# A change to a kernel

A Trainium2 kernel in Tile. Each change is traced through the code before it is run; then its result is given, and at the end why.

## The inputs

From the reference program:

~~~python
D_MODEL = 2048
BATCH = 1
SEQ = 256
DEPTH = 2
DIFF_HEADS = 8
DIFF_HEAD_DIM = 64
DIFF_WIDTH = DIFF_HEADS * 2 * DIFF_HEAD_DIM
PARTIAL_ROPE_DIM = DIFF_HEAD_DIM // 4
MLA_HEADS = 8
MLA_Q_RANK = 512
MLA_KV_RANK = 256
MLA_NOPE_DIM = 128
MLA_ROPE_DIM = 64
MLA_V_DIM = 128
MLA_WIDTH = MLA_HEADS * MLA_V_DIM
IN_SIZES = (DIFF_WIDTH, DIFF_WIDTH, DIFF_WIDTH, MLA_Q_RANK, MLA_KV_RANK, MLA_ROPE_DIM, D_MODEL, D_MODEL)
IN_COLS = 3 * DIFF_WIDTH + MLA_Q_RANK + MLA_KV_RANK + MLA_ROPE_DIM + 2 * D_MODEL
D_FF = -((-8 * D_MODEL) // (3 * 256)) * 256
PLE_DIM = 256
ROPE_THETA = 500000.0
Q_BLOCK = 128
NORM_EPS = 1e-6
SUBLN_EPS = 1e-5
kernel_name = 'hybrid_diffattn_mla_gated_encoder'
_drawn_inputs = setup_inputs
def setup_inputs(seed: int = 0) -> dict:
    key = jax.random.key(seed)
    ks = iter(jax.random.split(key, 32))
    f32 = jnp.float32
    def w(shape, fan_in):
        return jax.random.normal(next(ks), shape, f32) * (fan_in ** -0.5)
    def gain(shape):
        return 1.0 + 0.02 * jax.random.normal(next(ks), shape, f32)
    x = jax.random.normal(next(ks), (BATCH, SEQ, D_MODEL), f32)
    p = jax.random.normal(next(ks), (DEPTH, BATCH, SEQ, PLE_DIM), f32)
    offsets = jax.random.randint(next(ks), (BATCH, 1), 0, SEQ, dtype=jnp.int32)
    positions = jnp.arange(SEQ, dtype=jnp.int32)[None, :] + offsets
    return {
        'x': x,
        'p': p,
        'positions': positions,
        'g_mix': gain((DEPTH, D_MODEL)),
        'w_in': w((DEPTH, D_MODEL, IN_COLS), D_MODEL),
        'lambda_q1': 0.1 * jax.random.normal(next(ks), (DEPTH, DIFF_HEAD_DIM), f32),
        'lambda_k1': 0.1 * jax.random.normal(next(ks), (DEPTH, DIFF_HEAD_DIM), f32),
        'lambda_q2': 0.1 * jax.random.normal(next(ks), (DEPTH, DIFF_HEAD_DIM), f32),
        'lambda_k2': 0.1 * jax.random.normal(next(ks), (DEPTH, DIFF_HEAD_DIM), f32),
        'g_subln': gain((DEPTH, 2 * DIFF_HEAD_DIM)),
        'g_q_latent': gain((DEPTH, MLA_Q_RANK)),
        'w_q_up': w((DEPTH, MLA_Q_RANK, MLA_HEADS * (MLA_NOPE_DIM + MLA_ROPE_DIM)), MLA_Q_RANK),
        'g_kv_latent': gain((DEPTH, MLA_KV_RANK)),
        'w_kv_up': w((DEPTH, MLA_KV_RANK, MLA_HEADS * (MLA_NOPE_DIM + MLA_V_DIM)), MLA_KV_RANK),
        'w_branch_diff': w((DEPTH, DIFF_WIDTH, D_MODEL), DIFF_WIDTH),
        'w_branch_mla': w((DEPTH, MLA_WIDTH, D_MODEL), MLA_WIDTH),
        'w_out': w((DEPTH, D_MODEL, D_MODEL), D_MODEL),
        'g_ffn': gain((DEPTH, D_MODEL)),
        'w_gate_up': w((DEPTH, D_MODEL, 2 * D_FF), D_MODEL),
        'w_down': w((DEPTH, D_FF, D_MODEL), D_FF),
        'w_ple_in': w((DEPTH, PLE_DIM, D_MODEL), PLE_DIM),
        'g_ple': gain((DEPTH, D_MODEL)),
        'w_ple_gate': w((DEPTH, D_MODEL, D_MODEL), D_MODEL),
        'g_final': gain((D_MODEL,)),
    }
def setup_inputs(seed=0):
    import zlib
    import numpy as np
    out = dict(_drawn_inputs(seed))
    spreads = {}
    factors = {'g_mix': 3.196,
     'g_subln': 5.048,
     'g_q_latent': 8.0,
     'g_kv_latent': 8.0,
     'g_ffn': 3.364,
     'g_ple': 153.422,
     'g_final': 23.891}
    for name, (base, spread) in spreads.items():
        noise = np.random.default_rng([zlib.crc32(name.encode()), seed]).standard_normal(out[name].shape)
        drawn = base * np.exp(spread * noise) if base else spread * noise
        out[name] = jnp.asarray(drawn.astype(out[name].dtype))
    for name, factor in factors.items():
        out[name] = (out[name] * factor).astype(out[name].dtype)
    return out
~~~

## The kernel

This version passes the check below.

~~~python
import itertools
import math
from contextlib import ExitStack
import numpy as np
import concourse.bass as bass
import concourse.tile as tile
from concourse import mybir
from concourse._compat import with_exitstack
from concourse.masks import make_identity
F32 = mybir.dt.float32
F32R = mybir.dt.float32r
I32 = mybir.dt.int32
AF = mybir.ActivationFunctionType
ALU = mybir.AluOpType
AX = mybir.AxisListType
P = 128
T = 256
DM = 2048
NC = DM // P
DEPTH = 2
DH = 8
MH = 8
QR = 512
KVR = 256
DFF = 5632
NF = DFF // P
PLE = 256
THETA = 500000.0
EPS = 1e-6
SUB_EPS = 1e-5
MLA_SCALE = (128 + 64) ** -0.5
FF_PARTS = ((0, 14), (14, 28), (28, 44))
PT = 8
W_BUFS = 4
WARM = 8
NO_SYNC = mybir.DependencyInfo(mybir.DependencyClass.NoSync, mybir.DependencyReason.DATA)
TWO_PI = 2.0 * math.pi
C1 = 6.28125
C2 = float(np.float32(math.floor((TWO_PI - C1) * 2.0**20) / 2.0**20))
C3 = float(np.float32(TWO_PI - C1 - C2))
ROUND = 12582912.0
PI_IN = float(np.nextafter(np.float32(math.pi), np.float32(0)))
@with_exitstack
def encoder(ctx, tc, x, p, positions, cols, lams, wq, wk, wv, wcq, wckv, wkr, wga, wgb,
            w_q_up, w_kn, w_v, w_bd, w_bm, w_out, w_gate, w_up, w_down, w_pin, w_pg, rope_c, out):
    nc = tc.nc
    V, A, PE = nc.vector, nc.scalar, nc.tensor
    PSUM = bass.MemoryType.PSUM
    pool = lambda name, bufs=1, **k: ctx.enter_context(tc.tile_pool(name=name, bufs=bufs, **k))
    const = pool("const")
    wts = pool("wts")
    tmp = pool("tmp")
    stat = pool("stat")
    ps_mm = pool("ps_mm", 3, space=PSUM)
    ps_s = pool("ps_s", 3, space=PSUM)
    ps_at = pool("ps_at", 2, space=PSUM)
    def scratch(tag, bufs, n=T):
        return tmp.tile([P, n], F32, tag=tag, name=tag, bufs=bufs)
    def bank(ps=ps_at, tag="at", name="at", shape=(P, 2 * T)):
        return ps.tile(list(shape), F32, tag=tag, name=name)
    def tt(o, a, b, op):
        return V.tensor_tensor(out=o, in0=a, in1=b, op=op)
    def stt(o, a, s, b, op0, op1):
        return V.scalar_tensor_tensor(out=o, in0=a, scalar=s, in1=b, op0=op0, op1=op1)
    def ts(o, a, s1, s2, op0, op1=ALU.bypass):
        return V.tensor_scalar(out=o, in0=a, scalar1=s1, scalar2=s2, op0=op0, op1=op1)
    ua = [const.tile([P, 2 * T], F32R, name=f"ua{j}") for j in range(NC)]
    ub = [const.tile([P, 2 * T], F32R, name=f"ub{j}") for j in range(NC)]
    fb = [const.tile([P, 2, T], F32, name=f"fb{j}") for j in range(8)]
    fc = [const.tile([P, 2, T], F32, name=f"fc{j}") for j in range(2)]
    def fa(j, dt=F32):
        return const.tile([P, 2, T], dt, tag=f"fa{j}", name=f"fa{j}")
    xT = const.tile([P, NC, T], F32, name="xT")
    gcol = const.tile([P, cols.shape[1]], F32, name="gcol")
    rc = const.tile([P, rope_c.shape[1]], F32, name="rc")
    nc.scalar.dma_start(gcol, cols)
    off = {}
    at = 0
    for name, n in COLS:
        off[name] = at
        at += n
    def g(name, i=0):
        return gcol[:, off[name] + i : off[name] + i + 1]
    ident = const.tile([P, P], F32, name="ident")
    make_identity(nc, ident)
    ones = const.tile([P, P], F32, name="ones")
    V.memset(ones, 1.0)
    nc.gpsimd.dma_start(rc, rope_c)
    swap = rc[:, 4 : 4 + P]
    aside = [fa(j) for j in range(5)]
    posi = aside[0][:, 0, :].bitcast(I32)
    posf = aside[0][:, 1, :]
    nc.gpsimd.dma_start(posi, positions.to_broadcast([P, T]))
    def tables():
        V.tensor_copy(posf, posi)
        got = []
        for i, name in enumerate("pm"):
            ang, k, r, a = (aside[j + i][:, m, :] for j in (1, 3) for m in range(2))
            ts(ang, posf, rc[:, 2 * i : 2 * i + 1], None, ALU.mult)
            ts(k, ang, 1.0 / TWO_PI, ROUND, ALU.mult, ALU.add)
            ts(k, k, ROUND, None, ALU.subtract)
            stt(r, k, -C1, ang, ALU.mult, ALU.add)
            stt(r, k, -C2, r, ALU.mult, ALU.add)
            stt(r, k, -C3, r, ALU.mult, ALU.add)
            ts(r, r, PI_IN, -PI_IN, ALU.min, ALU.max)
            stt(a, r, -1.0, r, ALU.mult, ALU.min)
            ts(a, a, math.pi / 2, None, ALU.add)
            cs = const.tile([P, T], F32, name="cos_" + name)
            sn = const.tile([P, T], F32, name="sin_" + name)
            A.activation(cs, a, AF.Sin)
            A.activation(sn, r, AF.Sin)
            ts(sn, sn, rc[:, 2 * i + 1 : 2 * i + 2], None, ALU.mult)
            got += [cs, sn]
        return got
    neg_lam = const.tile([P, DEPTH], F32, name="neg_lam")
    gsub = const.tile([P, DEPTH], F32, name="gsub")
    lam_s = const.tile([P, DEPTH, 2], F32, name="lam_s")
    def lambdas():
        lam_in = fb[1].rearrange("p l (f d) -> p l f d", f=4)
        nc.gpsimd.dma_start(lam_in, lams.to_broadcast([P, DEPTH * 256]).rearrange("p (l f d) -> p l f d", l=DEPTH, f=4))
        for i in range(DEPTH):
            lam_init = 0.8 - 0.6 * math.exp(-0.3 * i)
            pr = fb[2][:, i, :128].rearrange("p (f d) -> p f d", f=2)
            tt(pr, lam_in[:, i, 0:2, :], lam_in[:, i, 2:4, :], ALU.mult)
            V.tensor_reduce(out=lam_s[:, i, :], in_=pr, axis=AX.X, op=ALU.add)
            A.activation(lam_s[:, i, :], lam_s[:, i, :], AF.Exp)
            tt(neg_lam[:, i : i + 1], lam_s[:, i, 1:2], lam_s[:, i, 0:1], ALU.subtract)
            ts(neg_lam[:, i : i + 1], neg_lam[:, i : i + 1], -lam_init, None, ALU.add)
            ts(gsub[:, i : i + 1], g("g_subln", i), 1.0 - lam_init, None, ALU.mult)
    def piece(src, n):
        w = wts.tile([P, PT * P], F32, tag="w32", name="w32", bufs=W_BUFS)
        hi = wts.tile([P, PT * P], F32R, tag="whi", name="whi", bufs=3)
        lo = wts.tile([P, PT * P], F32R, tag="wlo", name="wlo", bufs=3)
        m = n * P
        dst = w[:, :m]
        if len(src.shape) == 3:
            dst = dst.rearrange("p (a b) -> p a b", a=src.shape[1])
        nc.sync.dma_start(dst, src)
        last_split[:] = A.activation(hi[:, :m], w[:, :m], AF.Copy), tt(lo[:, :m], w[:, :m], hi[:, :m].bitcast(F32), ALU.subtract)
        if chores:
            with after_splits():
                chores.pop(0)()
        return hi, lo
    def squared(c):
        for j in range(c // 2, c // 2 + 2):
            A.activation(fb[j], xT[:, 2 * j : 2 * j + 2, :], AF.Square)
            if j:
                tt(fb[0], fb[0], fb[j], ALU.add)
    last_split, last_mm, chores = [], [], []
    def after_splits():
        stack = ExitStack()
        for i in last_split:
            stack.enter_context(tc.issue_after(i.ins))
        return stack
    def product(src, us):
        acc = bank(ps_mm, "mm", "mm")
        n = len(us)
        for a in range(0, n, PT):
            m = min(PT, n - a)
            hi, lo = piece(src[:, a * P : (a + m) * P], m)
            emit(acc, hi, lo, 0, us[a : a + m], a == 0, a + m == n)
        return acc
    def emit(acc, hi, lo, base, us, first, last):
        for j, u in enumerate(us):
            s = slice((base + j) * P, (base + j + 1) * P)
            PE.matmul(acc, hi[:, s], u, start=first and j == 0, stop=False)
            last_mm[:] = [PE.matmul(acc[:, T:], lo[:, s], u[:, :T], start=False, stop=last and j == len(us) - 1)]
    def small(src, us):
        kk = len(us)
        per = PT // kk
        for a in range(0, src.shape[0], per):
            hi, lo = piece(src[a : a + per].rearrange("n p m -> p n m"), PT)
            for j in range(per):
                acc = bank(ps_mm, "mm", "mm")
                emit(acc, hi, lo, j * kk, us, True, True)
                yield a + j, acc
    def joined(acc, o=None):
        t = scratch("join", 3)
        A.activation(t, acc[:, T:], AF.Copy)
        o = scratch("a", 4) if o is None else o
        tt(o, acc[:, :T], t, ALU.add)
        return o
    def split(u, src, gain=None):
        hi, lo = u[:, :T], u[:, T:]
        if gain is None:
            return A.activation(hi, src, AF.Copy), tt(lo, src, hi.bitcast(F32), ALU.subtract)
        return A.activation(hi, src, AF.Copy, scale=gain), stt(lo, src, gain, hi.bitcast(F32), ALU.mult, ALU.subtract)
    def rsqrt(src, n, eps, width):
        v, y, a = (stat.tile([P, 2 * DH], F32, tag="r" + s, name="r" + s, bufs=2)[:, :width] for s in "vya")
        ts(v, src, 1.0 / n, eps, ALU.mult, ALU.add)
        ts(y.bitcast(I32), v.bitcast(I32), -0.5, 1597463007.0, ALU.mult, ALU.add)
        for _ in range(3):
            stt(a, y, -0.5, y, ALU.mult, ALU.mult)
            tt(a, a, v, ALU.mult)
            stt(y, a, 1.5, y, ALU.add, ALU.mult)
        return y
    def square_into(acc, src, first):
        if first:
            A.activation(acc, src, AF.Square)
        else:
            sq = scratch("sq", 2)
            A.activation(sq, src, AF.Square)
            tt(acc, acc, sq, ALU.add)
    def norm(sums, n):
        s = bank()
        for j, a in enumerate(sums):
            for b in range(2):
                PE.matmul(s[:, b : b + 1], a[:, b * P : (b + 1) * P], ones[:, 0:1], start=j + b == 0, stop=j + b == len(sums))
        return rsqrt(s[:, 0:2], n, EPS, 2)
    def spread(col, copied=True):
        dg = stat.tile([P, 2, P], F32, tag="dg", name="dg", bufs=1)
        for b in range(2):
            ts(dg[:, b, :], ident, col[:, b : b + 1], None, ALU.mult)
        s = bank()
        PE.matmul(s[:, :T], ones, dg, start=True, stop=True)
        if not copied:
            return s[:, :T]
        row = stat.tile([P, T], F32, tag="row", name="row", bufs=2)
        A.activation(row, s[:, :T], AF.Copy)
        return row
    def normed(sums, one, two):
        got = [joined(one())]
        col = norm(sums, DM)
        got.append(joined(two()))
        return spread(col), col, got
    def squares():
        return stat.tile([P, T], F32, tag="ssq", name="ssq", bufs=3)
    def stream(us, gain):
        acc = squares()
        def add(c):
            split(us[c], xT[:, c, :], g(gain, c))
            square_into(acc, xT[:, c, :], c == 0)
        return acc, add
    def accumulate(n, acc):
        tt(xT[:, n, :], xT[:, n, :], acc[:, :T], ALU.add)
        tt(xT[:, n, :], xT[:, n, :], acc[:, T:], ALU.add)
    def rotated(a, c_, s_, o):
        r = bank()
        PE.matmul(r[:, :T], swap, a, start=True, stop=True)
        t = scratch("sh", 2)
        tt(t, r[:, :T], s_, ALU.mult)
        tt(o, a, c_, ALU.mult)
        tt(o, o, t, ALU.add)
    def scores(pairs):
        S = bank(ps_s, "S", "S", (P, 2, T))
        for b in range(2):
            for j, (q, k) in enumerate(pairs):
                PE.matmul(S[:, b, :], q[:, b * P : (b + 1) * P], k, start=j == 0, stop=j == len(pairs) - 1)
        return S
    def exps(S, E, scale):
        nm, sm, rs = (stat.tile([P, 2], F32, tag=t, name=t, bufs=4) for t in ("nm", "sm", "rsum"))
        V.tensor_reduce(out=nm, in_=S, axis=AX.X, op=ALU.max, negate=True)
        ts(nm, nm, scale, None, ALU.mult)
        for b in range(2):
            last_exp[0] = A.activation(E[:, b, :], S[:, b, :], AF.Exp, bias=nm[:, b : b + 1], scale=scale, accum_out=sm[:, b : b + 1])
        V.reciprocal(out=rs, in_=sm)
        return rs
    def turned(W, parts=False):
        tp = bank(shape=(P, 2, T))
        for kb in range(2):
            for b in range(2):
                PE.transpose(tp[:, kb, b * P : (b + 1) * P], W[:, b, kb * P : (kb + 1) * P], ident)
        wt = [tmp.tile([P, 2, T], F32R if parts else F32, tag="wt", name="wt", bufs=4) for _ in range(1 + parts)]
        A.activation(wt[0], tp, AF.Copy)
        if not parts:
            return wt[0]
        tt(wt[1], tp, wt[0].bitcast(F32), ALU.subtract)
        return wt
    def head(vals, kb, h):
        return vals[:, kb, h // 4, (h % 4) * P : (h % 4 + 1) * P]
    def weights(tag="E", dt=F32):
        return tmp.tile([P, 2, T], dt, tag=tag, name=tag, bufs=2)
    last_exp = [None]
    ROPE16 = [(j + 8) if j < 8 else (j - 8) if j < 16 else j for j in range(32)]
    def values(src, us, load=None):
        vals = stat.tile([P, 2, 2, 512], F32, tag="vals", name="vals", bufs=1)
        n = len(us)
        for half in range(2):
            banks = [bank(ps_mm, "mm", "mmv") for _ in range(2)]
            small = load and half == 0
            for a, m in ((0, 1), (1, 1), *((a, 2) for a in range(2, n, 2))) if small else ((a, 2) for a in range(0, n, 2)):
                if small:
                    load(a, m)
                hi, lo = piece(src[half][:, a * 512 : (a + m) * 512], 4 * m)
                for j in range(m):
                    s = slice(j * 512, (j + 1) * 512)
                    for b in range(2):
                        xh = us[a + j][:, b * P : (b + 1) * P]
                        xl = us[a + j][:, T + b * P : T + (b + 1) * P]
                        PE.matmul(banks[b], xh, hi[:, s], start=a + j == 0, stop=False)
                        PE.matmul(banks[b], xl, hi[:, s], start=False, stop=False)
                        last_mm[:] = [PE.matmul(banks[b], xh, lo[:, s], start=False, stop=a + j == n - 1)]
                if half or a + m < n:
                    yield
            for b in range(2):
                A.activation(vals[:, b, half, :], banks[b], AF.Copy)
            if not half:
                yield vals
    warm = bank()
    for _ in range(WARM):
        PE.matmul(warm[:, :P], ones, ones, start=True, stop=True)
    def load(c, m):
        tc.keep_in_program_order(nc.sync.dma_start(xT[:, c : c + m, :], x[:, c : c + m, :]))
        for j in range(c, c + m):
            split(ua[j], xT[:, j, :], g("g_mix0", j))
    for L in range(DEPTH):
        steps = values(wv[L], ua, None if L else load)
        for vd in steps:
            if L == 0 and vd is not None:
                chores.extend(lambda c=c: squared(c) for c in range(0, NC, 4))
                for _ in range(4):
                    next(steps)
                with after_splits():
                    rcol = norm([fb[0][:, j, :] for j in range(2)], DM)
                    next(steps)
                    R = spread(rcol)
                    cos_p, sin_p, cos_m, sin_m = tables()
                    lambdas()
                break
            if L:
                next(steps)
                rcol = norm([acc], DM)
                next(steps)
                R = spread(rcol)
                break
        for v in steps:
            vd = vd if v is None else v
        for b in range(2):
            ts(vd[:, b], vd[:, b], rcol[:, b : b + 1], None, ALU.mult)
        cr, sr, crm, srm = (fc[j // 2][:, j % 2, :] for j in range(4))
        for o, t in ((cr, cos_p), (sr, sin_p), (crm, cos_m), (srm, sin_m)):
            tt(o, t, R, ALU.mult)
        qk = [(ub[h], fa(h, F32R).rearrange("p c t -> p (c t)")) for h in range(DH)]
        def queries_keys(h):
            for which, w in enumerate((wq, wk)):
                a = joined(product(w[L, h], ua))
                sh = scratch("sh", 2)
                V.stream_shuffle(sh, a, ROPE16)
                tt(sh, sh, sr, ALU.mult)
                tt(a, a, cr, ALU.mult)
                tt(a, a, sh, ALU.add)
                split(qk[h][which], a)
        cq, ckv = ub[8:12], ub[12:14]
        kr = stat.tile([P, T], F32, tag="kr", name="kr", bufs=1)
        qr = [fc[j // 2][:, j % 2, :] for j in range(4)]
        def latent(us, w, raws):
            ss = squares()
            for c in range(len(us)):
                tt(raws[c], joined(product(w[L, c], ua)), R, ALU.mult)
                square_into(ss, raws[c], c == 0)
            return ss
        def latent_norm(us, gain, raws, col):
            rl = spread(col)
            for c in range(len(us)):
                stt(raws[c], raws[c], g(f"{gain}{L}", c), rl, ALU.mult, ALU.mult)
                split(us[c], raws[c])
        def key_up(n):
            joined(product(w_kn[L, n], ckv), fb[n][:, 1, :])
        def query_up(n):
            acc = product(w_q_up[L, n], cq)
            if n < MH:
                joined(acc, fb[n][:, 0, :])
            else:
                rotated(joined(acc), cos_m, sin_m, qr[n - MH])
        rkv = [fb[7][:, j, :] for j in range(2)]
        rq = [fb[5 + j // 2][:, j % 2, :] for j in range(4)]
        skv = latent(ckv, wckv, rkv)
        sq = latent(cq, wcq, rq)
        col = norm([skv], KVR)
        queries_keys(0)
        latent_norm(ckv, "g_kv_latent", rkv, col)
        col = norm([sq], QR)
        queries_keys(1)
        latent_norm(cq, "g_q_latent", rq, col)
        def beside():
            for h in range(2, DH):
                if h < 6:
                    key_up(2 * h - 4)
                    key_up(2 * h - 3)
                elif h == 6:
                    query_up(0)
                    query_up(1)
                else:
                    rotated(joined(product(wkr[L, 0], ua)), crm, srm, kr)
                yield
                queries_keys(h)
                yield
            for some in ((8, 2, 3), (9, 4), (10, 5), (11, 6, 7)):
                for n in some:
                    query_up(n)
                yield
        def gate(w, store, n):
            tt(store(n), joined(product(w[L, n], ua)), R, ALU.mult)
        def gate_a(n):
            if n % 2 == 0:
                gas.append(fa(n // 2))
            return gas[n // 2][:, n % 2, :]
        def gate_b(n):
            return fb[n // 2][:, n % 2, :]
        gas = []
        def sigmoid(sg):
            si = A.activation(sg, sg, AF.Sigmoid)
            tc.add_manual_dep(si.ins, last_exp[0].ins.name, NO_SYNC, reason="one change of tables")
        fill = beside()
        od = []
        ssd = stat.tile([P, 2 * DH], F32, tag="ssd", name="ssd", bufs=1)
        def diff_weights(h):
            q, k = qk[h]
            E, r = [weights(), weights("E1")], []
            for c in range(2):
                d = slice(c * 64, (c + 1) * 64)
                qh, ql, kh, kl = q[d, :T], q[d, T:], k[d, :T], k[d, T:]
                r.append(exps(scores([(qh, kh), (qh, kl), (ql, kh)]), E[c], 0.125))
            ts(r[1], r[1], neg_lam[:, L : L + 1], None, ALU.mult)
            for b in range(2):
                ts(E[0][:, b, :], E[0][:, b, :], r[0][:, b : b + 1], None, ALU.mult)
                stt(E[0][:, b, :], E[1][:, b, :], r[1][:, b : b + 1], E[0][:, b, :], ALU.mult, ALU.add)
            return E[0]
        def diff_out(h, W):
            wt = turned(W)
            yield
            o = bank()
            for b in range(2):
                for kb in range(2):
                    PE.matmul(o[:, b * P : (b + 1) * P], wt[:, kb, b * P : (b + 1) * P], head(vd, kb, h), start=kb == 0, stop=kb == 1)
            f = fa(h)
            od.append(f[:, 0, :])
            A.activation(od[h], o[:, :T], AF.Copy)
            for b in range(2):
                A.activation(f[:, 1, :P], od[h][:, b * P : (b + 1) * P], AF.Square, accum_out=ssd[:, 2 * h + b : 2 * h + b + 1])
        def pipelined(weigh, put, heads, step):
            W = weigh(0)
            for h in range(heads):
                step()
                nxt = weigh(h + 1) if h + 1 < heads else None
                out = put(h, W)
                next(out)
                step()
                next(out, None)
                W = nxt
        pipelined(diff_weights, diff_out, DH, lambda: next(fill, None))
        for _ in fill:
            pass
        rd = rsqrt(ssd, P, SUB_EPS, 2 * DH)
        ods = ub[:8]
        for h in range(DH):
            t = bank()
            for b in range(2):
                o = od[h][:, b * P : (b + 1) * P]
                ts(o, o, rd[:, 2 * h + b : 2 * h + b + 1], None, ALU.mult)
                PE.transpose(t[:, b * P : (b + 1) * P], o, ident)
            split(ods[h], t[:, :T], gsub[:, L : L + 1])
        vm, = (v for v in values(w_v[L], ckv) if v is not None)
        oms = ub[8:]
        todo = iter(range(NC))
        def mla_weights(h):
            d = slice((h % 2) * 64, (h % 2) * 64 + 64)
            E = weights()
            r = exps(scores([(fb[h][:, 0, :], fb[h][:, 1, :]), (qr[h // 2][d], kr[d])]), E, MLA_SCALE)
            for b in range(2):
                ts(E[:, b, :], E[:, b, :], r[:, b : b + 1], None, ALU.mult)
            return E
        def mla_out(h, W):
            v = head(vm, slice(None), h)
            vs = weights("E1", F32R)
            vh, vl = vs[:, :, :P], vs[:, :, P:]
            A.activation(vh, v, AF.Copy)
            tt(vl, v, vh.bitcast(F32), ALU.subtract)
            wh, wl = turned(W, True)
            yield
            o = bank()
            for kb in range(2):
                for j, (a, b) in enumerate(((vh, wh), (vh, wl), (vl, wh))):
                    PE.matmul(o[:, :T], a[:, kb, :], b[:, kb, :], start=kb + j == 0, stop=kb + j == 3)
            split(oms[h], o[:, :T])
        pipelined(mla_weights, mla_out, MH, lambda: gate(wga, gate_a, next(todo)))
        for n in range(NC):
            gate(wgb, gate_b, n)
        ms = ua
        for n in range(NC):
            ga, gb = gas[n // 2][:, n % 2, :], gate_b(n)
            sigmoid(ga)
            sigmoid(gb)
            yd = joined(product(w_bd[L, n], ods))
            tt(yd, yd, ga, ALU.mult)
            ym = joined(product(w_bm[L, n], oms))
            tt(ym, ym, gb, ALU.mult)
            tt(yd, yd, ym, ALU.add)
            split(ms[n], yd)
        acc, add = stream(ub, f"g_ffn{L}")
        for n in range(NC):
            accumulate(n, product(w_out[L, n], ms))
            add(n)
        R, _, pre = normed([acc], lambda: product(w_gate[L, 0], ub), lambda: product(w_up[L, 0], ub))
        pT, es = ua[14:], []
        raw = fb[0]
        nc.scalar.dma_start(raw, p[L])
        for c in range(2):
            split(pT[c], raw[:, c, :])
        for part, (f0, f1) in enumerate(FF_PARTS):
            for f in range(f0, f1):
                a = pre.pop(0) if pre else joined(product(w_gate[L, f], ub))
                tt(a, a, R, ALU.mult)
                s = scratch("sig", 2)
                A.activation(s, a, AF.Sigmoid)
                tt(a, a, s, ALU.mult)
                tt(a, a, R, ALU.mult)
                b = pre.pop(0) if pre else joined(product(w_up[L, f], ub))
                tt(b, b, a, ALU.mult)
                split(ua[f - f0], b)
            last = part == len(FF_PARTS) - 1
            if last:
                acc, add = stream(ub, f"g_ple{L}")
            for n in range(NC):
                accumulate(n, product(w_down[L, n][:, f0 * P : f1 * P], ua[: f1 - f0]))
                if part == 1:
                    if n % 2 == 0:
                        es.append(fa(n // 2))
                    joined(product(w_pin[L, n], pT), es[n // 2][:, n % 2, :])
                if last:
                    add(n)
        R, _, pre = normed([acc], lambda: product(w_pg[L, 0], ub), lambda: product(w_pg[L, 1], ub))
        final = L == DEPTH - 1
        if final:
            sums = [squares(), squares()]
            def add(n):
                square_into(sums[n // (NC - 1)], xT[:, n, :], n % (NC - 1) == 0)
                A.activation(xT[:, n, :], xT[:, n, :], AF.Copy, scale=g("g_final", n))
        else:
            acc, add = stream(ua, f"g_mix{L + 1}")
        for n in range(NC):
            a = pre.pop(0) if pre else joined(product(w_pg[L, n], ub))
            tt(a, a, R, ALU.mult)
            s = scratch("sig", 2)
            A.activation(s, a, AF.Sigmoid)
            tt(s, s, es[n // 2][:, n % 2, :], ALU.mult)
            tt(xT[:, n, :], xT[:, n, :], s, ALU.add)
            add(n)
    R = spread(norm(sums, DM), copied=False)
    for n, m in ((0, 1), (1, 1), (2, 2), (4, 4), (8, 4), (12, 4)):
        o = xT[:, n : n + m, :]
        tt(o, o, R[:, None, :].to_broadcast([P, m, T]), ALU.mult)
        nc.sync.dma_start(out[:, n : n + m, :], o)
COLS = [("g_mix0", 16), ("g_mix1", 16), ("g_ffn0", 16), ("g_ffn1", 16), ("g_ple0", 16), ("g_ple1", 16), ("g_final", 16),
        ("g_q_latent0", 4), ("g_q_latent1", 4), ("g_kv_latent0", 2), ("g_kv_latent1", 2), ("g_subln", 2)]
def rope_constants():
    c = np.zeros((P, 4 + P), np.float32)
    f32 = np.float32
    for base, dim in ((0, 16), (2, 64)):
        inv = f32(THETA) ** (-np.arange(0, dim, 2, dtype=f32) / f32(dim))
        for q in range(P):
            d = q % 64
            if d < dim:
                c[q, base] = inv[d % (dim // 2)]
                c[q, base + 1] = -1.0 if d < dim // 2 else 1.0
    for q in range(P):
        c[q, 4 + (q ^ 32)] = 1.0
    return c
def tiles(w):
    d, k, n = w.shape
    w = w.reshape(d, k // P, P, n // P, P).transpose(0, 3, 2, 1, 4)
    return np.ascontiguousarray(w).reshape(d, n // P, P, k)
def wide(w):
    d, k, n = w.shape
    w = w.reshape(d, k // P, P, n // 512, 512).transpose(0, 3, 2, 1, 4)
    return np.ascontiguousarray(w).reshape(d, n // 512, P, k // P * 512)
def columns(v):
    return v.reshape(-1, P).T
def laid_out(a):
    a = {k: np.asarray(v) for k, v in a.items()}
    w_in = a["w_in"]
    cut = np.cumsum([0, 1024, 1024, 1024, QR, KVR, 64, DM, DM])
    z = [w_in[:, :, cut[j] : cut[j + 1]] for j in range(8)]
    up = a["w_q_up"].reshape(DEPTH, QR, MH, 192)
    kv = a["w_kv_up"].reshape(DEPTH, KVR, MH, 256)
    flat = lambda w: w.reshape(w.shape[0], w.shape[1], -1)
    named = {f"{n}{i}": a[n][i] for n in ("g_mix", "g_ffn", "g_ple", "g_q_latent", "g_kv_latent") for i in range(DEPTH)}
    named["g_final"] = a["g_final"]
    named["g_subln"] = a["g_subln"]
    return {
        "x": np.ascontiguousarray(a["x"][0].T.reshape(NC, P, T).transpose(1, 0, 2)),
        "p": np.ascontiguousarray(a["p"][:, 0].transpose(0, 2, 1).reshape(DEPTH, 2, P, T).transpose(0, 2, 1, 3)),
        "positions": np.ascontiguousarray(a["positions"]),
        "cols": np.ascontiguousarray(np.concatenate([columns(named[n]) for n, _ in COLS], axis=1)),
        "lams": np.ascontiguousarray(np.stack([a["lambda_q1"], a["lambda_q2"], a["lambda_k1"], a["lambda_k2"]], axis=1).reshape(1, -1)),
        "wq": tiles(z[0]), "wk": tiles(z[1]), "wv": wide(z[2]), "wcq": tiles(z[3]), "wckv": tiles(z[4]),
        "wkr": tiles(np.concatenate([z[5], z[5]], axis=2)), "wga": tiles(z[6]), "wgb": tiles(z[7]),
        "w_q_up": tiles(np.concatenate([flat(up[..., :128]), flat(up[..., 128:])], axis=2)),
        "w_kn": tiles(flat(kv[..., :128])), "w_v": wide(flat(kv[..., 128:])),
        "w_bd": tiles(a["w_branch_diff"]), "w_bm": tiles(a["w_branch_mla"]), "w_out": tiles(a["w_out"]),
        "w_gate": tiles(a["w_gate_up"][:, :, :DFF]), "w_up": tiles(a["w_gate_up"][:, :, DFF:]),
        "w_down": tiles(a["w_down"]), "w_pin": tiles(a["w_ple_in"]), "w_pg": tiles(a["w_ple_gate"]),
        "rope_c": rope_constants(),
    }
def kernel(**inputs):
    import concourse.bacc as bacc
    from concourse.bass_utils import run_bass_kernel_spmd
    nc = bacc.Bacc("TRN2", target_bir_lowering=False, num_devices=1)
    arrays, args = {}, []
    for name, a in laid_out(inputs).items():
        arrays[f"in_{name}"] = a
        args.append(nc.dram_tensor(f"in_{name}", a.shape, mybir.dt.from_np(a.dtype), kind="ExternalInput").ap())
    args.append(nc.dram_tensor("out_y", (P, NC, T), F32, kind="ExternalOutput").ap())
    with tile.TileContext(nc, schedule_with_timeline_sim=True) as tc:
        encoder(tc, *args)
    r = run_bass_kernel_spmd(nc, [arrays], core_ids=[0])
    y = r.results[0]["out_y"]
    return np.ascontiguousarray(y.transpose(2, 1, 0)).reshape(1, T, DM)
~~~

## The check

Each version is built for the chip and then run in the instruction-level simulator with its race detector on. The run must end, and the outputs must be finite and agree with the reference within bounds. A version can fail by a data race, a semaphore race, a deadlock, NaN or inf, wrong values, a read of memory that it has not written, or a refusal by the build. The simulator fills memory that was never written with NaN and refuses most reads of bytes that still belong to an earlier tile. Tile gives a tile its slot at its first write; tiles of one tag take their slots in the order in which the code first writes them, while other ready work may be reordered; a deadlock over slots is found when the kernel is built.

## Change 1, to the kernel above

~~~diff
--- before.py
+++ after.py
@@ -66,10 +66,11 @@
         return V.tensor_scalar(out=o, in0=a, scalar1=s1, scalar2=s2, op0=op0, op1=op1)
     ua = [const.tile([P, 2 * T], F32R, name=f"ua{j}") for j in range(NC)]
     ub = [const.tile([P, 2 * T], F32R, name=f"ub{j}") for j in range(NC)]
-    fb = [const.tile([P, 2, T], F32, name=f"fb{j}") for j in range(8)]
-    fc = [const.tile([P, 2, T], F32, name=f"fc{j}") for j in range(2)]
-    def fa(j, dt=F32):
-        return const.tile([P, 2, T], dt, tag=f"fa{j}", name=f"fa{j}")
+    def slot(name):
+        return lambda j, dt=F32: const.tile([P, 2, T], dt, tag=f"{name}{j}", name=f"{name}{j}")
+    fa, fb, fc = slot("fa"), slot("fb"), slot("fc")
+    def operand(t):
+        return t.rearrange("p c t -> p (c t)")
     xT = const.tile([P, NC, T], F32, name="xT")
     gcol = const.tile([P, cols.shape[1]], F32, name="gcol")
     rc = const.tile([P, rope_c.shape[1]], F32, name="rc")
@@ -116,11 +117,12 @@
     gsub = const.tile([P, DEPTH], F32, name="gsub")
     lam_s = const.tile([P, DEPTH, 2], F32, name="lam_s")
     def lambdas():
-        lam_in = fb[1].rearrange("p l (f d) -> p l f d", f=4)
+        lam_in = fb(1).rearrange("p l (f d) -> p l f d", f=4)
         nc.gpsimd.dma_start(lam_in, lams.to_broadcast([P, DEPTH * 256]).rearrange("p (l f d) -> p l f d", l=DEPTH, f=4))
+        prs = fb(2)
         for i in range(DEPTH):
             lam_init = 0.8 - 0.6 * math.exp(-0.3 * i)
-            pr = fb[2][:, i, :128].rearrange("p (f d) -> p f d", f=2)
+            pr = prs[:, i, :128].rearrange("p (f d) -> p f d", f=2)
             tt(pr, lam_in[:, i, 0:2, :], lam_in[:, i, 2:4, :], ALU.mult)
             V.tensor_reduce(out=lam_s[:, i, :], in_=pr, axis=AX.X, op=ALU.add)
             A.activation(lam_s[:, i, :], lam_s[:, i, :], AF.Exp)
@@ -143,10 +145,11 @@
         return hi, lo
     def squared(c):
         for j in range(c // 2, c // 2 + 2):
-            A.activation(fb[j], xT[:, 2 * j : 2 * j + 2, :], AF.Square)
+            sq0.append(fb(j))
+            A.activation(sq0[j], xT[:, 2 * j : 2 * j + 2, :], AF.Square)
             if j:
-                tt(fb[0], fb[0], fb[j], ALU.add)
-    last_split, last_mm, chores = [], [], []
+                tt(sq0[0], sq0[0], sq0[j], ALU.add)
+    last_split, last_mm, chores, sq0 = [], [], [], []
     def after_splits():
         stack = ExitStack()
         for i in last_split:
@@ -224,7 +227,7 @@
         got.append(joined(two()))
         return spread(col), col, got
     def squares():
-        return stat.tile([P, T], F32, tag="ssq", name="ssq", bufs=3)
+        return stat.tile([P, T], F32, tag="ssq", name="ssq", bufs=2)
     def stream(us, gain):
         acc = squares()
         def add(c):
@@ -239,8 +242,11 @@
         PE.matmul(r[:, :T], swap, a, start=True, stop=True)
         t = scratch("sh", 2)
         tt(t, r[:, :T], s_, ALU.mult)
-        tt(o, a, c_, ALU.mult)
-        tt(o, o, t, ALU.add)
+        tt(a, a, c_, ALU.mult)
+        tt(a, a, t, ALU.add)
+        split(o, a)
+    def three(q, k):
+        return [(q[:, :T], k[:, :T]), (q[:, :T], k[:, T:]), (q[:, T:], k[:, :T])]
     def scores(pairs):
         S = bank(ps_s, "S", "S", (P, 2, T))
         for b in range(2):
@@ -311,7 +317,7 @@
                 for _ in range(4):
                     next(steps)
                 with after_splits():
-                    rcol = norm([fb[0][:, j, :] for j in range(2)], DM)
+                    rcol = norm([sq0[0][:, j, :] for j in range(2)], DM)
                     next(steps)
                     R = spread(rcol)
                     cos_p, sin_p, cos_m, sin_m = tables()
@@ -327,10 +333,10 @@
             vd = vd if v is None else v
         for b in range(2):
             ts(vd[:, b], vd[:, b], rcol[:, b : b + 1], None, ALU.mult)
-        cr, sr, crm, srm = (fc[j // 2][:, j % 2, :] for j in range(4))
+        cr, sr, crm, srm = (t[:, j, :] for t in (fc(0), fc(1)) for j in range(2))
         for o, t in ((cr, cos_p), (sr, sin_p), (crm, cos_m), (srm, sin_m)):
             tt(o, t, R, ALU.mult)
-        qk = [(ub[h], fa(h, F32R).rearrange("p c t -> p (c t)")) for h in range(DH)]
+        qk = [(ub[h], operand(fa(h, F32R))) for h in range(DH)]
         def queries_keys(h):
             for which, w in enumerate((wq, wk)):
                 a = joined(product(w[L, h], ua))
@@ -341,8 +347,8 @@
                 tt(a, a, sh, ALU.add)
                 split(qk[h][which], a)
         cq, ckv = ub[8:12], ub[12:14]
-        kr = stat.tile([P, T], F32, tag="kr", name="kr", bufs=1)
-        qr = [fc[j // 2][:, j % 2, :] for j in range(4)]
+        kr = stat.tile([P, 2 * T], F32R, tag="kr", name="kr", bufs=1)
+        qn, kn, qr = [], [], ub[14:]
         def latent(us, w, raws):
             ss = squares()
             for c in range(len(us)):
@@ -355,15 +361,19 @@
                 stt(raws[c], raws[c], g(f"{gain}{L}", c), rl, ALU.mult, ALU.mult)
                 split(us[c], raws[c])
         def key_up(n):
-            joined(product(w_kn[L, n], ckv), fb[n][:, 1, :])
+            kn.append(operand(fb(n, F32R)))
+            split(kn[n], joined(product(w_kn[L, n], ckv)))
         def query_up(n):
-            acc = product(w_q_up[L, n], cq)
+            a = joined(product(w_q_up[L, n], cq))
             if n < MH:
-                joined(acc, fb[n][:, 0, :])
+                qn.append(operand(fa(n, F32R)))
+                split(qn[n], a)
             else:
-                rotated(joined(acc), cos_m, sin_m, qr[n - MH])
-        rkv = [fb[7][:, j, :] for j in range(2)]
-        rq = [fb[5 + j // 2][:, j % 2, :] for j in range(4)]
+                if n > MH + 1:
+                    qr.append(operand(fc(n - MH - 2, F32R)))
+                rotated(a, cos_m, sin_m, qr[n - MH])
+        raws = [t[:, m, :] for t in (fb(5), fb(6), fb(7)) for m in range(2)]
+        rq, rkv = raws[:4], raws[4:]
         skv = latent(ckv, wckv, rkv)
         sq = latent(cq, wcq, rq)
         col = norm([skv], KVR)
@@ -377,18 +387,19 @@
                 if h < 6:
                     key_up(2 * h - 4)
                     key_up(2 * h - 3)
-                elif h == 6:
-                    query_up(0)
-                    query_up(1)
-                else:
+                elif h == 7:
                     rotated(joined(product(wkr[L, 0], ua)), crm, srm, kr)
                 yield
                 queries_keys(h)
                 yield
-            for some in ((8, 2, 3), (9, 4), (10, 5), (11, 6, 7)):
+            settle(0)
+            for some in ((8, 0), (9, 1), (10, 2), (11, 3)):
                 for n in some:
                     query_up(n)
                 yield
+            settle(4)
+            for n in range(4, MH):
+                query_up(n)
         def gate(w, store, n):
             tt(store(n), joined(product(w[L, n], ua)), R, ALU.mult)
         def gate_a(n):
@@ -396,21 +407,22 @@
                 gas.append(fa(n // 2))
             return gas[n // 2][:, n % 2, :]
         def gate_b(n):
-            return fb[n // 2][:, n % 2, :]
-        gas = []
+            if n % 2 == 0:
+                gbs.append(fb(n // 2))
+            return gbs[n // 2][:, n % 2, :]
+        gas, gbs = [], []
         def sigmoid(sg):
             si = A.activation(sg, sg, AF.Sigmoid)
             tc.add_manual_dep(si.ins, last_exp[0].ins.name, NO_SYNC, reason="one change of tables")
         fill = beside()
-        od = []
+        od, ods = [], ub[:8]
         ssd = stat.tile([P, 2 * DH], F32, tag="ssd", name="ssd", bufs=1)
         def diff_weights(h):
             q, k = qk[h]
             E, r = [weights(), weights("E1")], []
             for c in range(2):
                 d = slice(c * 64, (c + 1) * 64)
-                qh, ql, kh, kl = q[d, :T], q[d, T:], k[d, :T], k[d, T:]
-                r.append(exps(scores([(qh, kh), (qh, kl), (ql, kh)]), E[c], 0.125))
+                r.append(exps(scores(three(q[d], k[d])), E[c], 0.125))
             ts(r[1], r[1], neg_lam[:, L : L + 1], None, ALU.mult)
             for b in range(2):
                 ts(E[0][:, b, :], E[0][:, b, :], r[0][:, b : b + 1], None, ALU.mult)
@@ -428,6 +440,15 @@
             A.activation(od[h], o[:, :T], AF.Copy)
             for b in range(2):
                 A.activation(f[:, 1, :P], od[h][:, b * P : (b + 1) * P], AF.Square, accum_out=ssd[:, 2 * h + b : 2 * h + b + 1])
+        def settle(h0):
+            rd = rsqrt(ssd[:, 2 * h0 : 2 * h0 + 8], P, SUB_EPS, 8)
+            for h in range(h0, h0 + 4):
+                t = bank()
+                for b in range(2):
+                    o, j = od[h][:, b * P : (b + 1) * P], 2 * (h - h0) + b
+                    ts(o, o, rd[:, j : j + 1], None, ALU.mult)
+                    PE.transpose(t[:, b * P : (b + 1) * P], o, ident)
+                split(ods[h], t[:, :T], gsub[:, L : L + 1])
         def pipelined(weigh, put, heads, step):
             W = weigh(0)
             for h in range(heads):
@@ -441,22 +462,13 @@
         pipelined(diff_weights, diff_out, DH, lambda: next(fill, None))
         for _ in fill:
             pass
-        rd = rsqrt(ssd, P, SUB_EPS, 2 * DH)
-        ods = ub[:8]
-        for h in range(DH):
-            t = bank()
-            for b in range(2):
-                o = od[h][:, b * P : (b + 1) * P]
-                ts(o, o, rd[:, 2 * h + b : 2 * h + b + 1], None, ALU.mult)
-                PE.transpose(t[:, b * P : (b + 1) * P], o, ident)
-            split(ods[h], t[:, :T], gsub[:, L : L + 1])
         vm, = (v for v in values(w_v[L], ckv) if v is not None)
         oms = ub[8:]
         todo = iter(range(NC))
         def mla_weights(h):
             d = slice((h % 2) * 64, (h % 2) * 64 + 64)
             E = weights()
-            r = exps(scores([(fb[h][:, 0, :], fb[h][:, 1, :]), (qr[h // 2][d], kr[d])]), E, MLA_SCALE)
+            r = exps(scores(three(qn[h], kn[h]) + three(qr[h // 2][d], kr[d])), E, MLA_SCALE)
             for b in range(2):
                 ts(E[:, b, :], E[:, b, :], r[:, b : b + 1], None, ALU.mult)
             return E
@@ -478,7 +490,7 @@
             gate(wgb, gate_b, n)
         ms = ua
         for n in range(NC):
-            ga, gb = gas[n // 2][:, n % 2, :], gate_b(n)
+            ga, gb = (t[n // 2][:, n % 2, :] for t in (gas, gbs))
             sigmoid(ga)
             sigmoid(gb)
             yd = joined(product(w_bd[L, n], ods))
@@ -493,7 +505,7 @@
             add(n)
         R, _, pre = normed([acc], lambda: product(w_gate[L, 0], ub), lambda: product(w_up[L, 0], ub))
         pT, es = ua[14:], []
-        raw = fb[0]
+        raw = fb(0)
         nc.scalar.dma_start(raw, p[L])
         for c in range(2):
             split(pT[c], raw[:, c, :])
~~~

### Trace

1. The hunks in order.
 - `slot` makes `fa`, `fb`, `fc` per-call tiles of tags `fa{j}`, `fb{j}`, `fc{j}`; `operand` flattens one to [128, 512].
 - `lambdas` takes `fb(1)` and `fb(2)`; `squared` collects `fb(0..7)` in `sq0`.
 - Tag `ssq` goes from 3 buffers to 2.
 - `rotated` works in place in `a` and splits into `o`; `three` makes three hi/lo pairs.
 - `norm` reads `sq0[0]`; `cr` to `srm` come from `fc(0)`, `fc(1)`; `kr` becomes F32R [128, 512]; `qr` starts as `ub[14:]`.
 - `key_up` and `query_up` split into `fb(n)`, `fa(n)`, `ub[14..15]`, `fc(0..1)`; the raws take `fb(5..7)`.
 - `beside` drops the two early query products and adds `settle(0)` and `settle(4)`; the block after `pipelined` goes.
 - `gbs` is filled as `gas` is; MLA scores use six pairs; `raw` is `fb(0)`.

2. Start-up tiles. The chores run with c=0, 4, 8, 12, so j is 0,1; 2,3; 4,5; 6,7, and `sq0.append(fb(j))` precedes `sq0[j]` with equal indices. Is `fb(1)` retaken while its square is live? `tt(sq0[0], sq0[0], sq0[j], ALU.add)` reads it at once, and `lambdas` is called after `norm` has read `sq0[0]`. The DMA fills all of `lam_in` (2·4·64 = 512 columns). In `prs`, columns 0..127 of each row are written by the product before the reduction reads them. No unwritten bytes appear.

3. Two `ssq` buffers: is a third ever needed? `skv` and `sq` are together live: two. In layer 1 the mix accumulator precedes them, but `rcol = norm([acc], DM)` reads it for the last time before either is written. At the end, the ple accumulator is read in `normed` before `sums[0]` is written at n=0; `sums[1]` is first written at n=15 (15//15=1, 15%15=0) and reuses that released slot. Every awaited release depends only on earlier code, so two suffice.

4. Space. `kr` grows from 1024 to 2048 bytes per partition, and `ssq` shrinks from 3·1024 to 2·1024. The net is zero; the `fa`, `fb`, `fc` tags keep 2048 bytes each, F32R being four bytes like F32. PSUM tags are untouched.

5. Step count. `beside` yields twice for each h=2..7, which is 12, then four times; `pipelined` calls it 16 times, at calls 2h+1 and 2h+2 of head h. Calls 1, 3, 5, 7 run `key_up` for 0,1; 2,3; 4,5; 6,7. Call 2 makes queries 2, before `weigh(2)` in trip h=1. Call 9 yields alone, call 10 makes queries 6 before `weigh(6)` in trip 5, call 11 makes `kr`, and call 12 makes queries 7 before `weigh(7)` in trip 6. Nothing is read before it is made.

6. `settle(0)` comes in call 13, at the start of trip h=6. Are `od[0..3]` there? `diff_out` has finished for heads 0..5, so yes. It overwrites `ub[0..3]`, the queries of heads whose scores were all traced earlier; those reads come first through tile dependencies. It reads `ssd[:, 0:8]`, written by heads 0..3. `settle(4)` runs in the drain loop after call 16 and after `next(out, None)` of head 7, so `od[7]`, `ssd[:, 8:16]` and the reads of `ub[4..7]` all precede it. The scalar column j runs over 0..7 within `rd` of width 8: for h=7, b=1 it is 7. Both halves agree with the old result.

7. The `fa` chain. For index 0: key of head 0, then `f` in `diff_out(0)`, then `qn[0]` in call 13, after `settle(0)` has transposed `od[0]`. `query_up(1)`, `(2)`, `(3)` follow in calls 14 to 16, and 4..7 come after `settle(4)`. The appends go 0..7, so `qn[n]` is the tile just appended. Does `gate_a` take a tile while its query is awaited? `weigh(0)` precedes gate 0 on `fa(0)`; in trip h, gate 2h takes `fa(h)`, while `weigh(h)` came one trip earlier. At h=7, gate 14 takes `fa(7)` after `weigh(7)` in trip 6. The margin is a single call at each h from 1 on and none at h=0, yet the order holds throughout. Layer 1 keys on `fa` follow the last reads of `es`.

8. The `fb` chain. The raws on `fb(5..7)` are last read in the two `latent_norm` calls, before `fill` starts. `kn[n]` then lives until `weigh(7)`; `gate_b(0)` comes after the whole MLA pipeline. Even n appends, odd n reuses, so `gbs[7]` exists for n=15. `raw = fb(0)` follows the last read of `gbs[0]` in the branch loop.

9. `qr` and `fc`. n=8 uses `ub[14]`, n=9 `ub[15]`, n=10 appends `fc(0)` as `qr[2]`, n=11 appends `fc(1)` as `qr[3]`. Could these displace the live tables? `cr`, `sr` are last read in call 12, `crm`, `srm` in call 11; `fc(0)` is taken in call 15 and `fc(1)` in call 16. Also, `oms = ub[8:]` makes `oms[6]` and `oms[7]` the same tiles as `qr[0]` and `qr[1]`, which serve heads 0..3 only, while `oms[6]` is written by `put(6)`. `ckv` in `ub[12:14]` is read by `values` before any `oms` write.

10. `rotated` in place: is `a` overwritten before the swap product sees it? The matmul reading `a` is traced first, and Tile orders the following Vector write behind that read. The result is a·cos plus swapped·sin, as before; `split` fills both halves of every destination, `kr` included. The fp32 `a` and `swap` stay a matching pair.

11. MLA scores. The products are hi·hi, hi·lo and lo·hi for 128 contraction rows, then the same for 64 rows starting at 0 or 64 on both operands. All six are F32R on both sides, written as F32R by `split`. Each has 128 stationary columns and 256 moving ones, and the [128, 2, 256] fp32 output is exactly one 2 KiB bank. Does the second `start` harm b=0? The Trainium skill, under "PSUM — Partial Sum Buffer", says `first_mm` clears bits over the bank but no data; b=0 has all six products by then, and b=1 overwrites, then adds. The same page warns that different row tiles must not write one bank at the same time. The 128-row and 64-row products both include the rows of the second and sit in the same accumulation, an arrangement the two-pair form had too; overlapping rows leave no pair of disjoint row tiles here. The dropped lo·lo term is second order in the rounding, so values stay close.

12. PSUM banks under `at`: `settle` takes one bank per head, fills both halves by transposes and reads it in `split`. At call 13 no earlier `at` bank is awaiting a later read, so two buffers rotate freely.

13. Forecast: no fault was found. The riskiest new access is `qn[h]` on `fa(h)` next to `gas.append(fa(n // 2))`; it is closed by `W = weigh(0)` for query 0 and by `nxt = weigh(h + 1) if h + 1 < heads else None`, which reads each later query a trip before its slot is retaken. A pass is expected.

Verdict before the run: it passes the check (chance of passing: 88 in 100).

### Result

The version passed the check.

## Why change 1 passed

A near version deadlocked:

~~~text
DeadlockException: Deadlock detected!
Tile fb7_597 (needed by I-699, InstTensorTensor from kernel.py::62) is waiting for a slot of tag 'fb7' (without tag= or offset=, a tile's tag is its name) of pool 'const' (bufs=1); all of that tag's slots are held by fb7_596.
Tile fb5_593 (needed by I-804, InstTensorTensor from kernel.py::62) is waiting for a slot of tag 'fb5' (without tag= or offset=, a tile's tag is its name) of pool 'const' (bufs=1); all of that tag's slots are held by fb5_592.
[cut]
~~~

From that version to this one:

~~~diff
--- before.py
+++ after.py
@@ -373,5 +373,5 @@
                     qr.append(operand(fc(n - MH - 2, F32R)))
                 rotated(a, cos_m, sin_m, qr[n - MH])
-        raws = [fb(j)[:, m, :] for j in (5, 6, 7) for m in range(2)]
+        raws = [t[:, m, :] for t in (fb(5), fb(6), fb(7)) for m in range(2)]
         rq, rkv = raws[:4], raws[4:]
         skv = latent(ckv, wckv, rkv)
~~~

The tightest place is the six latent halves. `slot` makes a new tile at every call, each `fb` tag has one slot, and `rkv` and `rq` must keep two halves per tag alive together. This version writes `for t in (fb(5), fb(6), fb(7)) for m in range(2)`: the tuple is evaluated once, so both halves are views of one tile.

The near version's `fb(j)[:, m, :]` called `fb(j)` for each m, giving two tiles per tag. In `latent`, the first half of tag `fb7` is written, then `tt(raws[c], ...)` with c=1 needs the other tile's slot. The message says this: `fb7_597`, needed by an InstTensorTensor, waits while `fb7_596` holds the slot. `fb7_596` is released only after `latent_norm` reads it, but that needs `norm([skv], KVR)`, whose sum needs the square of the second half. That closes the cycle. `fb5_593` behind `fb5_592` is the same fault in `rq`.

The deciding rule is one slot per tag here, held until the tile's last access; the message shows the one slot and its holder, and the dependency cycle comes from the code. The earlier kernel was protected because `fb[7]` was one tile made once. The simulator pass settles nothing about the chip.

The trace in hindsight. The forecast was right, but no step decided the main risk. Step 8 covers only when the raws are last read and step 13 ranks `qn[h]` on `fa(h)` riskiest; neither asks whether two halves share one tile.

Step 8: "`kn[n]` then lives until `weigh(7)`" is false: `mla_weights(h)` reads only `kn[h]`, so its last read is `weigh(n)`.

Step 12: "fills both halves" of the bank is false: two 128-column transposes fill columns 0 to 255 of 512, all that `split` reads.

The recounted 16 yields, calls 13 to 16, the zero net space and the two `ssq` buffers hold. The result settles that no tag deadlocks at build.

To carry over. When fixed tiles become a function that makes a tile per call on a one-slot tag, count the calls, comprehensions included: views that must live together need one call whose tile they share.
